# Hybrid transformer block: memory attention, linear recurrence, gated linear attention, gated FFN

A Trainium2 kernel in Tile, and a series of changes to it. Each change is traced through the code, then its result is given.

The kernel builds a program of units, most of them fetching one weight tile and running matmuls, with steps of other work woven between them. `split` writes a value as a float32r `hi` on ScalarE and the remainder `lo` on VectorE, and `mm3` accumulates hi·hi, hi·lo and lo·hi into a PSUM bank on TensorE. Most intermediates take a slot of tag "s", `NSLOT = 53` in all, which returns after the tile's last reader; most weights use tags "raw" (or "s" for the tiles of `load` in `seven`), "whi" and "wlo", prepared `AHEAD` units early. Memory attention, the linear recurrence and gated linear attention feed three gated branches whose sum goes on to the residual and the feed-forward part; `v_fast` and `g_fast` form their products by a seven-multiplication block scheme over shared sums in `hsum`. Data dependencies and slot releases, tracked from each tile's accesses, order the engines.

## The inputs

The reference program's inputs, by name, type and shape:

~~~text
x: float32 [1, 512, 1024]
mem: float32 [1, 256, 1024]
norm_mix: float32 [1, 1024]
w_in: float32 [1, 1024, 6928]
rnn_conv_w: float32 [1, 4, 768]
rnn_conv_b: float32 [1, 768]
rg_w_a: float32 [1, 8, 96, 96]
rg_b_a: float32 [1, 8, 96]
rg_w_x: float32 [1, 8, 96, 96]
rg_b_x: float32 [1, 8, 96]
rg_lambda: float32 [1, 768]
gla_w_decay: float32 [1, 16, 384]
gla_b_decay: float32 [1, 384]
gla_norm: float32 [1, 768]
mem_norm: float32 [1, 1024]
w_mem_kv: float32 [1, 1024, 1536]
w_branch: float32 [1, 3, 768, 1024]
w_out: float32 [1, 1024, 1024]
norm_ffn: float32 [1, 1024]
w_up: float32 [1, 1024, 6144]
ffn_conv_w: float32 [1, 3, 6144]
ffn_conv_b: float32 [1, 6144]
w_down: float32 [1, 3072, 1024]
final_norm: float32 [1024]
~~~

## The kernel

This version passes the check below. Parts that the changes do not touch are left out, as marked.

~~~python
from contextlib import ExitStack
import concourse.bass as bass
import concourse.tile as tile
from concourse import mybir
from concourse._compat import with_exitstack
from concourse.masks import make_identity
F32 = mybir.dt.float32
F32R = mybir.dt.float32r
BF16 = mybir.dt.bfloat16
I32 = mybir.dt.int32
U8 = mybir.dt.uint8
AF = mybir.ActivationFunctionType
ALU = mybir.AluOpType
AX = mybir.AxisListType
PSUM = bass.MemoryType.PSUM
P = 128
D = 1024
KD = D // P
S = 512
NT = S // P
MEM = 256
NMT = MEM // P
MIX = 768
NM = MIX // P
H = 4
DK = 96
DV = 192
CH = 64
LOW = 16
FF = 3072
NF = FF // P
EPS = 1e-6
LRU_C = 8.0
NSLOT = 53
NWB = 3
AHEAD = 2
BRANCHES = (2, 0, 1)
NRAW = 4
HT = S // 2
NWARM = 9
C_GMIX = 0
C_CONVW, C_CONVB, C_BA, C_BX, C_LAM = 8, 40, 48, 56, 64
C_BDEC, C_GNORM, C_FCW, C_FCB = 72, 76, 82, 226
C_GMEM = 274
NPAR = 282
NB = 8
HALF = D // 2
@with_exitstack
def trunk(ctx: ExitStack, tc: tile.TileContext, x, xT, mem, memT, par, wdecay, wch, wv, wg, wmk,
          wmv, wrg, wbr, wout, wup, wdown, wdown2, gffn, gfin, out):
    nc = tc.nc
    pool = lambda name, bufs, **kw: ctx.enter_context(tc.tile_pool(name=name, bufs=bufs, **kw))
# ... lines 53 to 60 left out
    def nm(s):
        uid[0] += 1
        return f"{s}_{uid[0]}"
    def fslot(shape=(P, S)):
        return apool.tile(list(shape), F32, tag="s", name=nm("f"))
    def rslot(shape=(P, S)):
        return apool.tile(list(shape), F32R, tag="s", name=nm("r"))
    def mslot(dt=F32, shape=(P, S)):
        return hpool.tile(list(shape), dt, tag="m", name=nm("m"), bufs=8)
    def bank(shape=(P, S)):
        return psm.tile(list(shape), F32, tag="mm", name=nm("mm"))
    def sbank(shape=(P, S)):
        return pss.tile(list(shape), F32, tag="sm", name=nm("sm"))
    def stat(n, p=P):
        return small.tile([p, n], F32, tag=f"st{n}", name=nm("st"), bufs=12)
    def split(hi, lo, src, eng=None):
        nc.scalar.activation(hi, src, AF.Copy)
        (eng or nc.vector).tensor_tensor(out=lo, in0=src, in1=hi.bitcast(F32), op=ALU.subtract)
    def mm3(ps, terms, first=True, last=True, more=False):
        seq = [p for a, b, c, d in terms for p in ((a, c), (a, d))] + [(b, c) for a, b, c, d in terms]
        for i, (l, r) in enumerate(seq):
            nc.tensor.matmul(ps, lhsT=l, rhs=r, start=first and i == 0,
                             stop=last and i == len(seq) - 1, skip_group_check=more)
# ... lines 84 to 95 left out
    def meansq(src, acc, width):
        junk = small.tile([P, src.shape[-1]], BF16, tag="junk", name=nm("junk"), bufs=2)
        nc.scalar.activation(junk, src, AF.Square, scale=width ** -0.5, accum_out=acc)
# ... lines 99 to 101 left out
    def unit(dram, n, fn, parts=1):
        w = {}
        i = sum(1 for k, *_ in prog if k == "unit")
        def ready():
            w["w"] = fetch(dram, n, parts)
            for h in behind.get(i, ()):
                h()
        prog.append(("unit", [(AHEAD, ready)], lambda: fn(w["w"])))
    def made_unit(pre, fn):
        prog.append(("unit", pre, fn))
    def step(fn):
        prog.append(("step", [], fn))
    def weave(units, steps, lead=0):
        done, m = 0, max(1, len(units) - lead)
        for i, u in enumerate(units):
            unit(*u)
            upto = len(steps) * max(0, i + 1 - lead) // m
            for s in steps[done:upto]:
                step(s)
            done = max(done, upto)
        for s in steps[done:]:
            step(s)
    def fetch(dram, n, parts):
        p = dram.shape[0]
        raw = wpool.tile([p, n], F32, tag="raw", name=nm("raw"), bufs=NRAW)
        loads.append(nc.sync.dma_start(raw, dram))
        if parts in (1, 3):
            hi = wpool.tile([p, n], F32R, tag="whi", name=nm("whi"))
            lo = wpool.tile([p, n], F32R, tag="wlo", name=nm("wlo"))
# ... lines 131 to 137 left out
        def w(j, m):
            q, r = divmod(j, m // 2)
            return tuple(a[:, r * n // m:(r + 1) * n // m] for a in ts[q])
# ... lines 141 to 154 left out
    HB = D // 2
    prm = const.tile([P, NPAR], F32, name="prm")
    nc.sync.dma_start(prm[:, :KD], par[:, :KD])
    ident = const.tile([P, P], F32, name="ident")
    make_identity(nc, ident)
    ones = const.tile([P, P], F32, name="ones")
    nc.gpsimd.memset(ones, 1.0)
    warm = const.tile([P, P], F32, name="warm")
# ... lines 163 to 167 left out
    def col(c, p=P):
        return prm[:p, c:c + 1]
    def add_square(acc, a):
        sq = fslot(a.shape)
        nc.scalar.activation(sq, a, AF.Square, scale=D ** -0.5)
        if acc is not None:
            nc.vector.tensor_tensor(out=sq, in0=sq, in1=acc, op=ALU.add)
        return sq
    def mean_square(acc, n):
        ps, v = sbank((P, n)), stat(n)
        for t in range(n):
            nc.tensor.matmul(ps[:, t:t + 1], lhsT=acc[:, t * P:(t + 1) * P], rhs=ones[:, 0:1], start=True, stop=True)
        nc.vector.tensor_scalar(out=v, in0=ps, scalar1=EPS, scalar2=None, op0=ALU.add)
        return v
    def row_bcast(rstd, n):
        rb = sbank((P, n * P))
        for t in range(n):
            dg = small.tile([P, P], F32, tag="dg", name=nm("dg"), bufs=2)
            nc.vector.tensor_scalar(out=dg, in0=ident, scalar1=rstd[:, t:t + 1], scalar2=None, op0=ALU.mult)
            nc.tensor.matmul(rb[:, t * P:(t + 1) * P], lhsT=ones, rhs=dg, start=True, stop=True)
        o = fslot((P, n * P))
        nc.scalar.activation(o, rb, AF.Copy)
        return o
    def channel_major(w, ks, rhs, lo=0, hi=S, ps=None):
        ps = bank() if ps is None else ps
        mm3(ps[:, lo:hi], [w(k, ks) + tuple(r[:, lo:hi] for r in rhs(k)) for k in range(ks)])
        return ps
    def token_units(dram, n, lhs, nt, evac, nk=4):
        pst = []
        def fn(i, w):
            if i == 0:
                pst.extend(bank((P, n)) for _ in range(nt))
            for t in range(nt):
                mm3(pst[t], [(*lhs(2 * i + j, t), *w(j, 2)) for j in range(2)], i == 0, i == nk - 1)
                if i == nk - 1:
                    evac(t, pst[t])
# ... lines 204 to 218 left out
    def seven(src, n, np, lhs, pre, read, far=AHEAD):
        raw, w, banks = {}, {}, {}
        def load(q, p):
            raw[q, p] = [fslot((P, n)) for _ in range(2)]
            for j in range(2):
                loads.append(nc.sync.dma_start(raw[q, p][j], src(q, p)[:, j, :]))
        def add(to, q, p):
            for j in range(2):
                nc.gpsimd.dma_start(raw[to, p][j], src(q, p)[:, j, :], accum_op=ALU.add)
        def direct(q, p):
            raw[q, p] = wpool.tile([P, 2, n], F32, tag="raw", name=nm("raw"), bufs=NRAW)
            loads.append(nc.sync.dma_start(raw[q, p], src(q, p)))
        def ready(key, q, p):
            hi = wpool.tile([P, 2, n], F32R, tag="whi", name=nm("whi"))
            lo = wpool.tile([P, 2, n], F32R, tag="wlo", name=nm("wlo"))
            if isinstance(raw[q, p], list):
                for j in range(2):
                    split(hi[:, j, :], lo[:, j, :], raw[q, p][j])
            else:
                split(hi, lo, raw.pop((q, p)))
            w[key, p] = hi, lo
        def run(key, p):
            ws = w.pop((key, p))
            b = key[0]
            for i in range(2):
                if key[1] == "1" and p == 0:
                    banks[b, i] = bank((P, n))
                mm3(banks[b, i], [(*lhs(key, p, j, i), ws[0][:, j, :], ws[1][:, j, :]) for j in range(2)],
                    key[1] == "1" and p == 0, p == np - 1, key[1] != "1")
                if p == np - 1:
                    read(key, i, banks[b, i])
        steps = {
            "a1": ("B11", [(6, lambda p: load("B11", p))]),
            "a2": ("B21", [(far, lambda p: direct("B21", p))]),
            "c1": ("B11", [(6, lambda p: add("B11", "B12", p))]),
            "c2": ("B22", [(far, lambda p: direct("B22", p))]),
            "b1": ("B11", [(6, lambda p: add("B11", "B22", p))]),
            "b2": ("B12", [(10, lambda p: load("B12", p)), (7, lambda p: add("B12", "B22", p))]),
            "b3": ("B11", [(6, lambda p: add("B11", "B21", p))]),
        }
        us = []
        for key, (q, before) in steps.items():
            for p in range(np):
                us.append(([(m, lambda f=f, p=p: f(p)) for m, f in before] +
                           [(AHEAD, lambda key=key, q=q, p=p: ready(key, q, p))] +
                           [(m, lambda f=f, p=p: f(p)) for m, f in pre.get(key, ())],
                           lambda key=key, p=p: run(key, p)))
        return us
    def blend(us, fast, steps=()):
        for i, u in enumerate(us):
            unit(*u)
            for l, f in ((fast, lambda v: made_unit(*v)), (steps, step)):
                for v in l[len(l) * i // len(us):len(l) * (i + 1) // len(us)]:
                    f(v)
    hh = hpool.tile([P, KD, S], F32R, name="hh", tag="hh")
    hl = hpool.tile([P, KD, S], F32R, name="hl", tag="hl")
    xs = {"T": [mslot() for _ in range(KD)], "r": []}
    def x_split(ks):
        for k in ks:
            r, g, src = (rslot(), rslot()), col(C_GMIX + k), xs["T"][k]
            nc.scalar.activation(r[0], src, AF.Copy, scale=g)
            nc.vector.scalar_tensor_tensor(out=r[1], in0=src, scalar=g, in1=r[0].bitcast(F32),
                                           op0=ALU.mult, op1=ALU.subtract)
            xs["r"].append(r)
    def x_squares(ks):
        for k in ks:
            xs["acc"] = add_square(xs.get("acc"), xs["T"][k])
    def x_rstd():
        xs["rstd"] = r = rsqrt(mean_square(xs.pop("acc"), NT))
        xs["sc"], xs["nsc"] = (const.tile([P, NT], F32, name=n) for n in ("xsc", "xnsc"))
        nc.vector.tensor_scalar(out=xs["sc"], in0=r, scalar1=DV ** -0.5, scalar2=None, op0=ALU.mult)
        nc.vector.tensor_scalar(out=xs["nsc"], in0=r, scalar1=-DV ** -0.5, scalar2=None, op0=ALU.mult)
    def x_bcast():
        xs["rb"] = row_bcast(xs["rstd"], NT)
    def x_norm(k):
        f = xs["T"][k]
        nc.vector.scalar_tensor_tensor(out=f, in0=f, scalar=col(C_GMIX + k), in1=xs["rb"], op0=ALU.mult, op1=ALU.mult)
        split(hh[:, k, :], hl[:, k, :], f)
    mq = []
    def queries(ps):
        r = (rslot(), rslot())
        split(*r, ps)
        mq.append(r)
    def start():
        raw = [wpool.tile([P, D], F32, tag="raw", name=nm("raw"), bufs=NRAW) for _ in range(2)]
        whi, wlo = ([wpool.tile([P, D], F32R, tag=t, name=nm(t)) for _ in range(2)] for t in ("whi", "wlo"))
        w = lambda a, u, k, n=1: a[u][:, k * P:(k + n) * P]
        for k in range(0, KD, 2):
            nc.sync.dma_start(xs["T"][k], xT[:, k, :])
            for u in range(2):
                nc.sync.dma_start(w(raw, u, k, 2), wch[u][:, k * P:(k + 2) * P])
            nc.sync.dma_start(xs["T"][k + 1], xT[:, k + 1, :])
            if k == 0:
                nc.sync.dma_start(prm[:, KD:], par[:, KD:])
        for k in range(0, KD, 2):
            x_split([k])
            for u in range(2):
                split(w(whi, u, k, 2), w(wlo, u, k, 2), w(raw, u, k, 2))
            x_split([k + 1])
        ps = [bank(), bank()]
        for q in range(0, KD, 2):
            seq = [(w(whi, u, k), xs["r"][k][j], u) for k in (q, q + 1) for u in range(2) for j in range(2)]
            seq += [(w(wlo, u, k), xs["r"][k][0], u) for k in (q, q + 1) for u in range(2)]
            for i, (a, b, u) in enumerate(seq):
                nc.tensor.matmul(ps[u], lhsT=a, rhs=b, start=q == 0 and i in (0, 2),
                                 stop=q == KD - 2 and i >= len(seq) - 2)
        x_squares(range(4))
        for p in ps:
            queries(p)
    step(start)
    qu = [(wch[i], D, lambda w: queries(channel_major(w, KD, lambda k: xs["r"][k]))) for i in range(2, NM)]
    xn = [lambda k=k: x_norm(k) for k in range(KD)]
    weave(qu[:1], [])
    behind[0] = [lambda: x_squares(range(4, KD))]
    weave(qu[1:2], [x_rstd])
    weave(qu[2:3], [lambda: mem_load(1), x_bcast])
    weave(qu[3:], xn[:2])
    mT = []
    mst = {}
    def mem_load(i):
        raw = wpool.tile([P, 4, MEM], F32, tag="raw", name=nm("raw"), bufs=NRAW)
        nc.sync.dma_start(raw, memT[:, 4 * i:4 * i + 4, :])
        def use():
            for j in range(4):
                r, g = rslot((P, 2, MEM)), col(C_GMEM + 4 * i + j)
                nc.scalar.activation(r[:, 0, :], raw[:, j, :], AF.Copy, scale=g)
                nc.vector.scalar_tensor_tensor(out=r[:, 1, :], in0=raw[:, j, :], scalar=g,
                                               in1=r[:, 0, :].bitcast(F32), op0=ALU.mult, op1=ALU.subtract)
                mT.append(r)
            for j in (0, 2):
                mst["acc"] = add_square(mst.get("acc"), raw[:, j:j + 2, :])
        use()
    def mem_rstd():
        with tc.high_priority():
            mem_rsqrt(mst.pop("acc"))
    def mem_rsqrt(acc):
        nc.vector.tensor_tensor(out=acc[:, 0, :], in0=acc[:, 0, :], in1=acc[:, 1, :], op=ALU.add)
        mst["r"] = rsqrt(mean_square(acc[:, 0, :], NMT))
    def mem_bcast():
        mst["rb"] = row_bcast(mst["r"], NMT)
    mk = []
    pending = []
    def key_unit(i):
        def fn(w):
            ps = bank((P, MEM))
            mm3(ps, [(*w(k, KD), mT[k][:, 0, :], mT[k][:, 1, :]) for k in range(KD)])
            pending.append((i, ps))
            while i >= 3 and pending:
                keys(*pending.pop(0))
        return wmk[i], D, fn
    def keys(i, ps):
        f = fslot((P, MEM))
        nc.vector.tensor_tensor(out=f, in0=ps, in1=mst["rb"], op=ALU.mult)
        halves = (slice(0, 64), slice(64, P)) if i % 3 == 1 else (slice(0, P),)
        for hf, rows in enumerate(halves):
            r = rslot((P, 2, MEM))
            if len(halves) == 2:
                nc.vector.memset(r[halves[1 - hf]].bitcast(F32), 0.0)
            split(r[rows, 0, :], r[rows, 1, :], f[rows])
            mk.append(r)
    mvp = []
    def mem_values():
        mvp.extend([[[mslot(F32R, (P, 2, 256)) for j in range(2)] for pr in range(2)] for t in range(NMT)])
        for t in range(NMT):
            for pr in range(2):
                for j in range(2):
                    nc.gpsimd.memset(mvp[t][pr][j][:, 0, DV:].bitcast(F32), 0.0)
    def value_units(pr):
        def evac(t, ps):
            hi, lo = (m[:, :, 0:DV] for m in mvp[t][pr])
            src, g = ps.rearrange("p (a b) -> p a b", a=2), mst["r"][:, t:t + 1]
            nc.scalar.activation(hi, src, AF.Copy, scale=g)
            nc.vector.scalar_tensor_tensor(out=lo, in0=src, scalar=g, in1=hi.bitcast(F32),
                                           op0=ALU.mult, op1=ALU.subtract)
        return token_units(wmv[pr], 2 * DV, lambda k, t: tuple(mT[k][:, j, t * P:(t + 1) * P] for j in range(2)),
                           NMT, evac)
    behind[2] = [lambda: mem_load(0)]
    vu = value_units(0) + value_units(1)
    step(mem_rstd)
    ku = [key_unit(i) for i in range(NM)]
    weave(ku[:3], xn[2:4])
    step(mem_bcast)
    weave(ku[3:], xn[4:6])
    weave(vu[:2], xn[6:] + [mem_values])
    weave(vu[2:], [])
    hT = lambda k, t: (hh[:, k, t * P:(t + 1) * P], hl[:, k, t * P:(t + 1) * P])
    def proj_in(i, evac):
        return wch[i], D, lambda w: evac(channel_major(w, KD, lambda k: (hh[:, k, :], hl[:, k, :])))
    xr = [None] * NB
    def conv(src, b):
        f = fslot((DK, S))
        nc.scalar.activation(f, src, AF.Identity, scale=col(C_CONVW + 24 + b, DK), bias=col(C_CONVB + b, DK))
        for j in (2, 1, 0):
            n = 3 - j
            nc.vector.scalar_tensor_tensor(out=f[:, n:], in0=src[:, :S - n], scalar=col(C_CONVW + 8 * j + b, DK),
                                           in1=f[:, n:], op0=ALU.mult, op1=ALU.add)
        xr[b] = f
    qs, ks, zr = [], [], []
    dpool = pool("spill", 1, space=bass.MemoryType.DRAM)
    qk = [dpool.tile([DK, S], F32, tag=f"qk{i}", name=nm("qk")) for i in range(2 * H)]
    def piece(ps, i):
        b, r = divmod(i, 3)
        if r == 0:
            zr.append(fslot((DK, S)))
        nc.scalar.activation(zr[b][32 * r:32 * r + 32, :], ps[DK:P], AF.Copy)
        if r == 2:
            conv(zr[b], 4 + b)
    def rnn_evac(ps, i):
        conv(ps[:DK], i)
        piece(ps, i)
    def qk_evac(ps, i):
        f = fslot()
        nc.scalar.activation(f[:DK], ps[:DK], AF.Copy, scale=DK ** -0.5 if i < 4 else 1.0)
        nc.gpsimd.dma_start(qk[i], f[:DK])
        piece(ps, 4 + i)
    oc = []
    def attention(pr):
        probs, PT = [], [[None] * NMT for _ in range(2)]
        def scores(t):
            ps = sbank((P, 2, MEM))
            tk = slice(t * P, (t + 1) * P)
            for j in range(2):
                mm3(ps[:, j, :], [(mq[m][0][:, tk], mq[m][1][:, tk], mk[n][:, 0, :], mk[n][:, 1, :])
                                  for m, n in ((3 * pr + j, 4 * pr + 2 * j), (3 * pr + j + 1, 4 * pr + 2 * j + 1))])
            mx, sm = stat(2), stat(2)
            nc.vector.tensor_reduce(out=mx, in_=ps, axis=AX.X, op=ALU.max)
            nc.vector.tensor_scalar(out=mx, in0=mx, scalar1=xs["nsc"][:, t:t + 1], scalar2=None, op0=ALU.mult)
            pb = fslot((P, 2, MEM))
            for j in range(2):
                nc.scalar.activation(pb[:, j, :], ps[:, j, :], AF.Exp, bias=mx[:, j:j + 1],
                                     scale=xs["sc"][:, t:t + 1],
                                     accum_out=sm[:, j:j + 1])
            nc.vector.reciprocal(sm, sm)
            for j in range(2):
                nc.vector.tensor_scalar(out=pb[:, j, :], in0=pb[:, j, :], scalar1=sm[:, j:j + 1], scalar2=None,
                                        op0=ALU.mult)
            probs.append(pb)
        def flip(j):
            for mt in range(NMT):
                pt = sbank()
                for t in range(NT):
                    nc.tensor.transpose(pt[:, t * P:(t + 1) * P], probs[t][:, j, mt * P:(mt + 1) * P], ident)
                PT[j][mt] = (rslot(), rslot())
                split(*PT[j][mt], pt)
        def values(i):
            ps = sbank()
            mm3(ps, [(*(m.rearrange("p a b -> p (a b)")[:, c:c + P] for m in mvp[mt][pr]), *PT[j][mt])
                     for c, j in (((0, 0),), ((128, 0), (192, 1)), ((320, 1),))[i] for mt in range(NMT)])
            r = (rslot(), rslot())
            split(*r, ps)
            oc.append(r)
        return [lambda t=t: scores(t) for t in range(NT)] + [lambda j=j: flip(j) for j in range(2)] + \
            [lambda i=i: values(i) for i in range(3)]
    weave([proj_in(6 + i, lambda ps, i=i: rnn_evac(ps, i)) for i in range(4)] +
          [proj_in(10 + i, lambda ps, i=i: qk_evac(ps, i)) for i in range(8)],
          attention(0) + attention(1))
    merged = []
    mr = []
    def branch(n, acts, d, gt=None):
        g = [gt]
        def gate(ps):
            g[0] = fslot()
            nc.scalar.activation(g[0], ps, AF.Sigmoid)
        def proj(w):
            pp = channel_major(w, NM, lambda k: acts[k])
            if n == BRANCHES[0]:
                merged.append(mslot())
                nc.vector.tensor_tensor(out=merged[d], in0=pp, in1=g[0], op=ALU.mult)
                return
            nc.vector.tensor_tensor(out=g[0], in0=pp, in1=g[0], op=ALU.mult)
            nc.vector.tensor_tensor(out=merged[d], in0=merged[d], in1=g[0], op=ALU.add)
            if n == BRANCHES[2]:
                r = (rslot(), rslot())
                split(*r, merged[d])
                mr.append(r)
        return [proj_in(18 + 8 * n + d, gate), (wbr[n, d], MIX, proj)]
    lsc, nsc = const.tile([P, NB], F32, name="lsc"), const.tile([P, NB], F32, name="nsc")
# ... lines 496 to 514 left out
    def lru_split(b):
        lru["x", b] = (rslot((DK, S)), rslot((DK, S)))
        split(*lru["x", b], xr[b])
    def lru_weights(g):
        return wrg[g], 8 * DK, lambda w: lru.__setitem__(("w", g), w), 2
# ... lines 520 to 535 left out
    def lru_square(b):
        a, w = lru["aw", b]
        nc.vector.tensor_tensor(out=w, in0=a, in1=a, op=ALU.mult)
        nc.vector.scalar_tensor_tensor(out=w, in0=w, scalar=1.0, in1=lru.pop((0, b)), op0=ALU.add, op1=ALU.mult)
    def lru_root(g):
        with tc.issue_after(lru["last"].ins):
            for i in range(4):
                w = lru["aw", 4 * g + i][1]
                nc.scalar.activation(w, w, AF.Sqrt)
    of = []
    def lru_scan(b):
# ... lines 547 to 556 left out
        for r in range(3):
# ... lines 558 to 561 left out
            nc.gpsimd.dma_start(of[t][o:o + 32, :], gi[32 * r:32 * r + 32, :])
    def lru_out(t):
        oa.append((rslot(), rslot()))
        split(*oa[t], of[t])
# ... lines 566 to 574 left out
    weave(b2[8:12], [s for p in zip(each(lru_scan, lo), each(lru_gates, hi)) for s in p])
    step(lambda: lru_decay(1))
    weave(b2[12:], each(lru_square, hi) + [lambda: lru_root(1)] + each(lru_scan, hi))
    HP = 2 * DV
    flat2 = lambda a: a.rearrange("p a b -> p (a b)")
    gla = {}
    vt = [[None, None] for _ in range(NT)]
    sg = [[None, None] for _ in range(NT)]
    chm = const.tile([DK, S], F32, name="chm")
    nc.gpsimd.memset(chm, 1.0)
    nc.gpsimd.memset(chm.rearrange("p (n c) -> p n c", c=P)[:, :, 0:1], 0.0)
    mki = const.tile([P, NT, P], U8, name="mki")
    def causal():
        msk = fslot((P, NT, P))
        nc.gpsimd.memset(msk, 1.0)
        nc.gpsimd.affine_select(out=msk, in_=msk, compare_op=ALU.is_ge, fill=0.0, base=0, pattern=[[0, NT], [1, P]],
                                channel_multiplier=-1)
        nc.vector.tensor_copy(mki, msk)
    hsum = {}
    def h_quarter(r, c, p):
        f = hsum["f", r, c, p] = fslot((P, 2, HT))
        a, b = (v[:, 4 * c - 4 + 2 * p:4 * c - 2 + 2 * p, (r - 1) * HT:r * HT].bitcast(F32) for v in (hh, hl))
        nc.vector.tensor_tensor(out=f, in0=a, in1=b, op=ALU.add)
        return f
    def h_ready(key, p):
        a, hsum[key, p] = hsum[key, p], (rslot((P, 2, HT)), rslot((P, 2, HT)))
        split(*hsum[key, p], a)
    def h_sum1(p):
        a, b = h_quarter(2, 1, p), h_quarter(2, 2, p)
        hsum["c1", p] = b
        nc.vector.tensor_tensor(out=b, in0=a, in1=b, op=ALU.subtract)
    def h_sum4(p):
        tt = nc.vector.tensor_tensor
        a, b, s3, s1 = h_quarter(1, 1, p), h_quarter(1, 2, p), hsum["f", 2, 1, p], hsum["f", 2, 2, p]
        tt(out=s3, in0=a, in1=s3, op=ALU.subtract)
        tt(out=a, in0=s1, in1=a, op=ALU.subtract)
        tt(out=b, in0=b, in1=a, op=ALU.add)
        hsum["c2", p], hsum["b1", p], hsum["b2", p] = b, a, s3
    def h_lhs(key, p, j, i):
        tk = slice(i * P, (i + 1) * P)
        if (key, p) in hsum:
            return tuple(a[:, j, tk] for a in hsum[key, p])
        k = 2 * p + j + (4 if key in ("a2", "b3") else 0)
        t = 2 + i if key == "b3" else i
        return hh[:, k, t * P:(t + 1) * P], hl[:, k, t * P:(t + 1) * P]
    def v_read(key, i, ps):
        tt = nc.vector.tensor_tensor
        z = ps[:, :HP]
        if key == "a1":
            if i == 0:
                gla["zd"] = fslot((P, NT, LOW))
            gla["k", i] = fslot((P, HP + LOW))
            nc.scalar.activation(gla["k", i], ps, AF.Copy)
        elif key == "a2":
            vt[i][0] = fslot((P, 2, DV))
            nc.scalar.activation(flat2(vt[i][0]), z, AF.Copy)
            nc.vector.tensor_copy(gla["zd"][:, i, :], ps[:, HP:])
        elif key in ("c1", "c2"):
            t = i + 2 if key == "c1" else i
            vt[t][1] = fslot((P, 2, DV))
            tt(out=flat2(vt[t][1]), in0=z, in1=gla["k", i][:, :HP], op=ALU.subtract)
        elif key in ("b1", "b2"):
            d = flat2(vt[i if key == "b1" else i + 2][1])
            tt(out=d, in0=d, in1=z, op=ALU.subtract)
        else:
            vt[2 + i][0] = fslot((P, 2, DV))
            k = gla.pop(("k", i))
            tt(out=flat2(vt[2 + i][0]), in0=k[:, :HP], in1=z, op=ALU.add)
            tt(out=gla["zd"][:, 2 + i, :], in0=k[:, HP:], in1=ps[:, HP:], op=ALU.add)
    def silu(t, hp):
        z = gla.pop(("z", t, hp))
        s = fslot((P, 2, DV))
        nc.scalar.activation(flat2(s), z, AF.Sigmoid)
        nc.vector.tensor_tensor(out=flat2(s), in0=flat2(s), in1=z, op=ALU.mult)
        sg[t][hp] = s
    def g_read(key, i, z):
        tt = nc.vector.tensor_tensor
        if key in ("a1", "a2"):
            d = gla[("g", i) if key == "a1" else ("z", i, 0)] = fslot((P, HP))
            nc.scalar.activation(d, z, AF.Copy)
        elif key in ("c1", "c2"):
            d = gla["z", i + 2 if key == "c1" else i, 1] = fslot((P, HP))
            tt(out=d, in0=z, in1=gla["g", i], op=ALU.subtract)
        elif key in ("b1", "b2"):
            d = gla["z", i if key == "b1" else i + 2, 1]
            tt(out=d, in0=d, in1=z, op=ALU.subtract)
        else:
            d = gla["z", i + 2, 0] = gla.pop(("g", i))
            tt(out=d, in0=d, in1=z, op=ALU.add)
    def v_fast():
        pre = {k: [(2, lambda p, k=k: h_ready(k, p))] for k in ("c1", "c2", "b1", "b2")}
        pre["c1"].append((7, h_sum1))
        pre["c2"].append((7, h_sum4))
        return seven(lambda q, p: wv[p, int(q[1]) - 1, int(q[2]) - 1], HP + LOW, 2, h_lhs,
                     pre, v_read, 4)
    def g_fast():
        return seven(lambda q, p: wg[p, int(q[1]) - 1, int(q[2]) - 1], HP, 2, h_lhs, {}, g_read, 4)
    def decay_in():
        wy = fslot((LOW, H, DK))
        nc.sync.dma_start(wy, wdecay)
        pz = sbank((LOW, S))
        for t in range(NT):
            nc.tensor.transpose(pz[:, t * P:(t + 1) * P], gla["zd"][:, t, :], ident)
        zd, wyr = (rslot((LOW, S)), rslot((LOW, S))), (rslot((LOW, H, DK)), rslot((LOW, H, DK)))
        split(*zd, pz)
        split(*wyr, wy)
        gla["z"] = zd, wyr
    ea, gc = [], []
    def qk_back():
        for i in range(2 * H):
            f = fslot()
            nc.gpsimd.dma_start(f[:DK], qk[i])
            (qs if i < 4 else ks).append(f)
    def decay_logit(h):
        zd, wyr = gla["z"]
        ps = sbank((DK, S))
        mm3(ps, [(wyr[0][:, h, :], wyr[1][:, h, :], zd[0], zd[1])])
        b = col(C_BDEC + h, DK)
        f, m = fslot((DK, S)), fslot((DK, S))
        nc.scalar.activation(f, ps, AF.Abs, bias=b)
        nc.vector.tensor_scalar(out=m, in0=ps, scalar1=b, scalar2=0.0, op0=ALU.add, op1=ALU.min)
        ea.append(f)
        gc.append(m)
    def decay_log():
        for h in range(H):
            last = nc.scalar.activation(ea[h], ea[h], AF.Exp, scale=-1.0)
        with tc.issue_after(last.ins):
            for h in range(H):
                gla["last"] = nc.scalar.activation(ea[h], ea[h], AF.Ln, bias=1.0)
    IG = 1.0 / 16.0
    dec = const.tile([DK, H, NT], F32, name="dec")
    qi = []
    by_chunk = lambda a: a.rearrange("p (n c) -> p n c", c=P)
    at = lambda a, i: by_chunk(a)[:, :, i:i + 1].broadcast_to([DK, NT, P])
    def decay_sum(h):
        nc.vector.tensor_tensor(out=gc[h], in0=gc[h], in1=ea[h], op=ALU.subtract)
        g = ea[h]
        nc.vector.tensor_tensor_scan(out=g, data0=chm, data1=gc[h], initial=0.0, op0=ALU.mult, op1=ALU.add)
        nc.vector.tensor_tensor(out=by_chunk(gc[h]), in0=at(g, P - 1), in1=by_chunk(g), op=ALU.subtract)
    def decay_apply(h):
        g = ea[h]
        m, e, q2 = fslot((DK, S)), fslot((DK, S)), fslot((DK, S))
        nc.vector.tensor_tensor(out=by_chunk(m), in0=by_chunk(g), in1=at(g, CH - 1), op=ALU.subtract)
        with tc.issue_after(gla["last"].ins):
            nc.scalar.activation(gc[h], gc[h], AF.Exp, scale=IG)
            nc.scalar.activation(q2, g, AF.Exp, scale=IG)
            nc.scalar.activation(e, m, AF.Exp, scale=IG)
            nc.scalar.activation(m, m, AF.Exp, scale=-IG)
        nc.vector.tensor_tensor(out=gc[h], in0=gc[h], in1=ks[h][:DK], op=ALU.mult)
        nc.vector.tensor_copy(dec[:, h, :], by_chunk(q2)[:, :, P - 1])
        nc.vector.tensor_tensor(out=q2, in0=q2, in1=qs[h][:DK], op=ALU.mult)
        qi.append(q2)
        nc.vector.tensor_tensor(out=qs[h][:DK], in0=qs[h][:DK], in1=e, op=ALU.mult)
        nc.vector.tensor_tensor(out=ks[h][:DK], in0=ks[h][:DK], in1=m, op=ALU.mult)
    kt = []
    def k_end(t):
        ps = sbank((P, H, DK))
        for h in range(H):
            nc.tensor.transpose(ps[:, h, :], gc[h][:, t * P:(t + 1) * P], ident[:DK, :DK])
        kt.append(fslot((P, H, DK)))
        nc.scalar.activation(kt[t], ps, AF.Copy)
    sT = []
    def intra(h):
        ps = sbank((P, NT, P))
        for t in range(NT):
            tk = slice(t * P, (t + 1) * P)
            nc.tensor.matmul(ps[:, t, :], lhsT=ks[h][:DK, tk], rhs=qs[h][:DK, tk], start=True, stop=True)
        f = fslot((P, NT, P))
        nc.gpsimd.memset(f, 0.0)
        nc.vector.copy_predicated(f, mki, ps)
        sT.append(f)
    states = [[None] * NT for _ in range(2)]
    def state(n, hp):
        st = states[hp][n + 1] = fslot((DK, 2, DV))
        ps = sbank((DK, 2, DV))
        for j in range(2):
            nc.tensor.matmul(ps[:, j, :], lhsT=kt[n][:, 2 * hp + j, :], rhs=vt[n][hp][:, j, :],
                             start=True, stop=True)
        if n == 0:
            nc.vector.tensor_copy(st, ps)
            return
        for j in range(2):
            nc.vector.scalar_tensor_tensor(out=st[:, j, :], in0=states[hp][n][:, j, :],
                                           scalar=dec[:, 2 * hp + j, n:n + 1], in1=ps[:, j, :],
                                           op0=ALU.mult, op1=ALU.add)
    def gla_out(t, hp):
        ps = sbank((P, 2, DV))
        for j in range(2):
            h = 2 * hp + j
            nc.tensor.matmul(ps[:, j, :], lhsT=sT[h][:, t, :], rhs=vt[t][hp][:, j, :], start=True, stop=t == 0)
            if t:
                nc.tensor.matmul(ps[:, j, :], lhsT=qi[h][:, t * P:(t + 1) * P], rhs=states[hp][t][:, j, :],
                                 start=False, stop=True)
        o = fslot((P, 2, DV))
        nc.vector.tensor_copy(o, ps)
        if t == 0:
            gla["ss", hp] = stat(2 * NT)
        for j in range(2):
            meansq(o[:, j, :], gla["ss", hp][:, 2 * t + j:2 * t + j + 1], DV)
        gla["o", t, hp] = o
    def gla_norm(hp):
        tot = stat(2 * NT)
        nc.vector.tensor_scalar(out=tot, in0=gla["ss", hp], scalar1=EPS, scalar2=None, op0=ALU.add)
        y = rsqrt(tot)
        for t in range(NT):
            o = gla.pop(("o", t, hp))
            for j in range(2):
                g = sg[t][hp][:, j, :]
                nc.vector.scalar_tensor_tensor(out=g, in0=o[:, j, :], scalar=y[:, 2 * t + j:2 * t + j + 1], in1=g,
                                               op0=ALU.mult, op1=ALU.mult)
    ob = []
    def gla_flip(m):
        pt = sbank()
        for t in range(NT):
            nc.tensor.transpose(pt[:, t * P:(t + 1) * P], flat2(sg[t][m // 3])[:, (m % 3) * P:(m % 3 + 1) * P], ident)
        hi, lo = rslot(), rslot()
        gn = col(C_GNORM + m)
        nc.scalar.activation(hi, pt, AF.Copy, scale=gn)
        nc.vector.scalar_tensor_tensor(out=lo, in0=pt, scalar=gn, in1=hi.bitcast(F32), op0=ALU.mult, op1=ALU.subtract)
        ob.append((hi, lo))
    step(causal)
    gates = {}
    def hold(n, d):
        def evac(ps):
            gates[n, d] = fslot()
            nc.scalar.activation(gates[n, d], ps, AF.Sigmoid)
        return proj_in(18 + 8 * n + d, evac)
    def held(n, acts, d):
        return wbr[n, d], MIX, lambda w: branch(n, acts, d, gates.pop((n, d)))[1][2](w)
    g0, p0 = [hold(0, d) for d in range(KD)], [held(0, oa, d) for d in range(KD)]
    g1 = [hold(1, d) for d in range(KD)]
    tiles, heads = range(NT), range(H)
    blend(g0[:2] + p0[:1] + g0[2:3] + p0[1:3] + g0[3:4], v_fast() + g_fast(), each(lru_out, range(NM)) + [lambda: None] * 15)
    weave(g0[4:], [decay_in] + each(decay_logit, heads) + [decay_log] + each(decay_sum, heads))
    weave(p0[3:], [qk_back] + each(decay_apply, heads))
    for u, steps in zip(g1, (
            each(k_end, tiles),
            each(intra, heads) + [lambda t=t: silu(t, 0) for t in tiles],
            [lambda n=n, hp=hp: state(n, hp) for n in range(2) for hp in range(2)],
            [lambda t=t: silu(t, 1) for t in tiles] + [lambda hp=hp: state(2, hp) for hp in range(2)] +
            [lambda t=t: gla_out(t, 0) for t in range(2)],
            [lambda t=t: gla_out(t, 0) for t in range(2, 4)] + [lambda t=t: gla_out(t, 1) for t in range(2)],
            [lambda: gla_norm(0)] + [lambda t=t: gla_out(t, 1) for t in range(2, 4)],
            each(gla_flip, range(3)) + [lambda: gla_norm(1)],
            each(gla_flip, range(3, 6)))):
        weave([u], steps)
    weave([held(1, ob, d) for d in range(KD)], [])
    x2 = [[None, None] for _ in range(NT)]
    def residual(j):
        for t in range(NT):
            x2[t][j] = mslot()
            nc.sync.dma_start(x2[t][j], x[t * P:(t + 1) * P, j * HB:(j + 1) * HB])
    gb = {}
    def gain_rows(src):
        for j in range(2):
            gb[j] = fslot()
            with tc.issue_after(loads[-1].ins):
                nc.sync.dma_start(gb[j], src[:, j * HB:(j + 1) * HB])
    msq = {}
    def down_units(wd, acts, after, between=None, left=None, nk=4):
        def evac(t, ps, c):
            nc.vector.tensor_tensor(out=x2[t][c], in0=x2[t][c], in1=ps, op=ALU.add)
            if c == 0:
                msq[t] = stat(2)
            meansq(x2[t][c], msq[t][:, c:c + 1], D)
            if c == 1:
                after(t)
            elif left is not None:
                left(t)
        lhs = lambda k, t: tuple(a[:, t * P:(t + 1) * P] for a in acts[k])
        add = lambda c: lambda t, ps: evac(t, ps, c)
        return token_units(wd[0], HB, lhs, NT, add(0), nk) + token_held(wd[1], HB, lhs, NT, add(1), between, nk)
    def rstd(t):
        tot, ss = stat(1), msq.pop(t)
        nc.vector.scalar_tensor_tensor(out=tot, in0=ss[:, 0:1], scalar=EPS, in1=ss[:, 1:2], op0=ALU.add, op1=ALU.add)
        return rsqrt(tot)
    def normed(t, j, y):
        xn = fslot()
        nc.vector.scalar_tensor_tensor(out=xn, in0=x2[t][j], scalar=y, in1=gb[j],
                                       op0=ALU.mult, op1=ALU.mult)
        return xn
    h2 = {}
    def norm2(t):
        y = rstd(t)
        h2["xn", t] = [normed(t, j, y) for j in range(2)]
    def norm2_flip(t):
        if t == 0:
            h2["h"] = hpool.tile([P, KD, S], F32R, name="h2h", tag="hh")
            h2["l"] = hpool.tile([P, KD, S], F32R, name="h2l", tag="hl")
        xn = h2.pop(("xn", t))
        for g in range(2):
            pt = sbank((P, 4, P))
            for k in range(4):
                nc.tensor.transpose(pt[:, k, :], xn[g][:, k * P:(k + 1) * P], ident)
# ... lines 869 to 876 left out
    def up_evac(ps, f):
        a = fslot()
        nc.scalar.activation(a, ps, AF.Identity, scale=col(C_FCW + 96 + f), bias=col(C_FCB + f))
        for j in (1, 2):
            nc.vector.scalar_tensor_tensor(out=a[:, j:], in0=ps[:, :S - j], scalar=col(C_FCW + 48 * (2 - j) + f),
                                           in1=a[:, j:], op0=ALU.mult, op1=ALU.add)
        return a
    uph = {}
    def up_done(ps, i, half, keep):
        uph[half] = up_evac(ps, NF * half + i)
        if half:
            a, b = uph[0], uph[1]
            nc.scalar.activation(a, a, AF.Gelu_apprx_tanh)
            nc.vector.tensor_tensor(out=a, in0=a, in1=b, op=ALU.mult)
            keep(a)
    def up_units(tiles, keep, early=0):
        us = []
        first = []
# ... lines 895 to 911 left out
    def down_fast(at, np, acts, first, last):
        a_in, a_sp = {}, {}
        def sums(p):
            A = {}
# ... lines 916 to 928 left out
        def sum4(p):
            a_in["c2", p] = a_in["a1", p]
            for j in range(2):
                nc.vector.tensor_tensor(out=a_in["a1", p][j], in0=a_in["a2", p][j], in1=a_in["b1", p][:, j, :],
                                        op=ALU.add)
# ... lines 934 to 942 left out
        def put(t, c, src, op=ALU.add):
            nc.vector.tensor_tensor(out=x2[t][c], in0=x2[t][c], in1=src, op=op)
# ... lines 945 to 965 left out
    def final_left(t):
        b = stat(1)
        nc.vector.tensor_scalar(out=b, in0=msq[t][:, 0:1], scalar1=EPS, scalar2=None, op0=ALU.add)
        xg = fslot()
        nc.gpsimd.tensor_tensor(out=xg, in0=x2[t][0], in1=gb[0], op=ALU.mult)
        lefts[t] = b, xg
# ... lines 972 to 988 left out
    acts = [[] for _ in range(3)]
    def halves(a):
        r = (rslot(), rslot())
        split(*r, a)
        acts[2].append(r)
# ... lines 994 to 999 left out
def _layouts(np, v):
    f = {k: np.asarray(a, dtype=np.float32) for k, a in v.items()}
    x, mem = f["x"][0], f["mem"][0]
    def rows(a):
        return a.reshape(a.shape[0] // P, P, a.shape[1]).transpose(1, 0, 2)
    def chan(a):
        n = a.shape[1] // P
        return rows(a).reshape(P, -1, n, P).transpose(2, 0, 1, 3).reshape(n, P, -1)
    def tok(a, c):
        n = a.shape[1] // c
        return rows(a).reshape(P, 4, 2, n, c).transpose(3, 1, 0, 2, 4).reshape(n, 4, P, 2 * c)
    def quarters(a):
        c = a.shape[1] // 2
        return a.reshape(2, 2, 2, P, 2, c).transpose(1, 0, 4, 3, 2, 5)
    def cols(a):
        return a.reshape(-1, P).T
# ... lines 1016 to 1022 left out
    def blocks(a):
        return a.reshape(NB, DK).T
# ... lines 1025 to 1054 left out
def kernel(**inputs):
# ... lines 1056 to 1060 left out
    for name, a in _layouts(np, inputs).items():
        a = np.ascontiguousarray(a)
        arrays[f"in_{name}"] = a
        args.append(nc.dram_tensor(f"in_{name}", a.shape, F32, kind="ExternalInput").ap())
    args.append(nc.dram_tensor("out", (S, D), F32, kind="ExternalOutput").ap())
# ... lines 1066 to 1070 left out
~~~

## The check

Each version is built for the chip and then run in the instruction-level simulator with its race detector on. The run must end, and the outputs must be finite and agree with the reference within bounds. A version can fail by a data race (a PSUM bank conflict among them), a semaphore race, a deadlock, NaN or inf, wrong values, a read of memory that it has not written, or a refusal by the build. The simulator fills memory that was never written with NaN and refuses most reads of bytes that still belong to an earlier tile. Tile gives a tile its slot at its first write; tiles of one tag take their slots in the order in which the code first writes them, while other ready work may be reordered; a deadlock over slots is found when the kernel is built.

## Change 1, to the kernel above

~~~diff
--- before.py
+++ after.py
@@ -27,6 +27,7 @@
 DV = 192
 CH = 64
 LOW = 16
+KZ = 5 * LOW
 FF = 3072
 NF = FF // P
 EPS = 1e-6
@@ -297,7 +298,12 @@
     mq = []
     def queries(ps):
         r = (rslot(), rslot())
-        split(*r, ps)
+        if len(mq) % 3 == 1:
+            for q, own, other in zip(r, (slice(0, 64), slice(64, P)), (slice(64, P), slice(0, 64))):
+                nc.scalar.activation(q[own], ps[own], AF.Copy)
+                nc.vector.tensor_tensor(out=q[other], in0=ps[own], in1=q[own].bitcast(F32), op=ALU.subtract)
+        else:
+            split(*r, ps)
         mq.append(r)
     def start():
         raw = [wpool.tile([P, D], F32, tag="raw", name=nm("raw"), bufs=NRAW) for _ in range(2)]
@@ -369,12 +375,16 @@
     def keys(i, ps):
         f = fslot((P, MEM))
         nc.vector.tensor_tensor(out=f, in0=ps, in1=mst["rb"], op=ALU.mult)
-        halves = (slice(0, 64), slice(64, P)) if i % 3 == 1 else (slice(0, P),)
-        for hf, rows in enumerate(halves):
+        if i % 3 != 1:
             r = rslot((P, 2, MEM))
-            if len(halves) == 2:
-                nc.vector.memset(r[halves[1 - hf]].bitcast(F32), 0.0)
-            split(r[rows, 0, :], r[rows, 1, :], f[rows])
+            split(r[:, 0, :], r[:, 1, :], f)
+            mk.append(r)
+            return
+        for own, other in ((slice(0, 64), slice(64, P)), (slice(64, P), slice(0, 64))):
+            r = rslot((P, 2, MEM))
+            nc.gpsimd.memset(r[other, 1, :].bitcast(F32), 0.0)
+            split(r[own, 0, :], r[own, 1, :], f[own])
+            nc.scalar.activation(r[other, 0, :], f[own], AF.Copy)
             mk.append(r)
     mvp = []
     def mem_values():
@@ -622,13 +632,15 @@
         z = ps[:, :HP]
         if key == "a1":
             if i == 0:
-                gla["zd"] = fslot((P, NT, LOW))
+                gla["zd"] = fslot((P, NT, KZ))
+                nc.gpsimd.memset(gla["zd"], 0.0)
             gla["k", i] = fslot((P, HP + LOW))
             nc.scalar.activation(gla["k", i], ps, AF.Copy)
         elif key == "a2":
             vt[i][0] = fslot((P, 2, DV))
             nc.scalar.activation(flat2(vt[i][0]), z, AF.Copy)
-            nc.vector.tensor_copy(gla["zd"][:, i, :], ps[:, HP:])
+            for c in range(0, KZ, 2 * LOW):
+                nc.vector.tensor_copy(gla["zd"][:, i, c:c + LOW], ps[:, HP:])
         elif key in ("c1", "c2"):
             t = i + 2 if key == "c1" else i
             vt[t][1] = fslot((P, 2, DV))
@@ -640,7 +652,8 @@
             vt[2 + i][0] = fslot((P, 2, DV))
             k = gla.pop(("k", i))
             tt(out=flat2(vt[2 + i][0]), in0=k[:, :HP], in1=z, op=ALU.add)
-            tt(out=gla["zd"][:, 2 + i, :], in0=k[:, HP:], in1=ps[:, HP:], op=ALU.add)
+            for c in range(0, KZ, 2 * LOW):
+                tt(out=gla["zd"][:, 2 + i, c:c + LOW], in0=k[:, HP:], in1=ps[:, HP:], op=ALU.add)
     def silu(t, hp):
         z = gla.pop(("z", t, hp))
         s = fslot((P, 2, DV))
@@ -669,16 +682,23 @@
                      pre, v_read, 4)
     def g_fast():
         return seven(lambda q, p: wg[p, int(q[1]) - 1, int(q[2]) - 1], HP, 2, h_lhs, {}, g_read, 4)
+    def decay_weights():
+        wy = fslot((KZ, H, DK))
+        nc.gpsimd.memset(wy, 0.0)
+        for c in range(0, KZ, 2 * LOW):
+            nc.sync.dma_start(wy[c:c + LOW], wdecay)
+        r = gla["wy"] = rslot((KZ, H, DK))
+        nc.scalar.activation(r, wy, AF.Copy)
+        lo = slice(4 * LOW, KZ)
+        nc.vector.tensor_tensor(out=r[lo], in0=wy[lo], in1=r[lo].bitcast(F32), op=ALU.subtract)
     def decay_in():
-        wy = fslot((LOW, H, DK))
-        nc.sync.dma_start(wy, wdecay)
-        pz = sbank((LOW, S))
+        pz = sbank((KZ, S))
         for t in range(NT):
             nc.tensor.transpose(pz[:, t * P:(t + 1) * P], gla["zd"][:, t, :], ident)
-        zd, wyr = (rslot((LOW, S)), rslot((LOW, S))), (rslot((LOW, H, DK)), rslot((LOW, H, DK)))
-        split(*zd, pz)
-        split(*wyr, wy)
-        gla["z"] = zd, wyr
+        z = gla["z"] = rslot((KZ, S))
+        nc.scalar.activation(z, pz, AF.Copy)
+        lo = slice(2 * LOW, 3 * LOW)
+        nc.vector.tensor_tensor(out=z[lo], in0=pz[lo], in1=z[lo].bitcast(F32), op=ALU.subtract)
     ea, gc = [], []
     def qk_back():
         for i in range(2 * H):
@@ -686,9 +706,8 @@
             nc.gpsimd.dma_start(f[:DK], qk[i])
             (qs if i < 4 else ks).append(f)
     def decay_logit(h):
-        zd, wyr = gla["z"]
         ps = sbank((DK, S))
-        mm3(ps, [(wyr[0][:, h, :], wyr[1][:, h, :], zd[0], zd[1])])
+        nc.tensor.matmul(ps, lhsT=gla["wy"][:, h, :], rhs=gla["z"], start=True, stop=True)
         b = col(C_BDEC + h, DK)
         f, m = fslot((DK, S)), fslot((DK, S))
         nc.scalar.activation(f, ps, AF.Abs, bias=b)
@@ -793,6 +812,7 @@
         nc.vector.scalar_tensor_tensor(out=lo, in0=pt, scalar=gn, in1=hi.bitcast(F32), op0=ALU.mult, op1=ALU.subtract)
         ob.append((hi, lo))
     step(causal)
+    step(decay_weights)
     gates = {}
     def hold(n, d):
         def evac(ps):
~~~

The change stores hi and lo halves of every third query in swapped partition halves, copies key hi parts into the other half, and folds the decay product into one 80-row matmul. Two things are to be checked: whether the unchanged `mm3` call in `scores` pairs each part of `mq[3 * pr + 1]` with its matching rows of `mk`, and whether `gla["z"]` and `gla["wy"]` align their three blocks and hold zeros between them.

`queries` runs once per block, so `len(mq) % 3 == 1` selects `mq[1]` and `mq[4]`. In `mq[1]`, `r[0]` holds head 0's 64 channels, hi in rows 0:64 and lo in 64:128; `r[1]` holds head 1's, hi in 64:128 and lo in 0:64. `mk[1]` has head 0's key hi in both halves of part 0, and lo over zeros in part 1. The unchanged `mm3` issues `(a, c)`, `(a, d)` and `(b, c)`. For head 0 the first two already sum hi·hi, lo·hi and hi·lo. Then `(b, c)` adds `mq[1][1]` times `mk[1][:, 0, :]`, which is head 1's query against head 0's keys. For head 1, `a` is `mq[1][0]`, head 0's query, against `mk[2]`; only `(b, c)` belongs.

`gla["z"]` has hi, lo, hi at rows 0, 32 and 64, and `gla["wy"]` has hi, hi, lo there. Both come from zeroed tiles, so rows 16:32 and 48:64 add nothing; this place holds.

A full-sized foreign product over 64 channels therefore enters every head's scores before `AF.Exp`, and the attention output is wrong.

Verdict: it gives wrong values.

Result: the version gave wrong values.

~~~text
output 0 (1, 512, 1024): relative error 5.404e-01 (under 2e-2 is asked for); farthest at (0, 47, 220): 36.42908477783203 for -37.7000617980957
~~~

## Change 2, to the kernel above

~~~diff
--- before.py
+++ after.py
@@ -704,15 +704,13 @@
     IG = 1.0 / 16.0
     dec = const.tile([DK, H, NT], F32, name="dec")
     qi = []
-    by_chunk = lambda a: a.rearrange("p (n c) -> p n c", c=P)
-    at = lambda a, i: by_chunk(a)[:, :, i:i + 1].broadcast_to([DK, NT, P])
-    def decay_sum(h):
+    def decay_apply(h):
+        by_chunk = lambda a: a.rearrange("p (n c) -> p n c", c=P)
+        at = lambda a, i: by_chunk(a)[:, :, i:i + 1].broadcast_to([DK, NT, P])
         nc.vector.tensor_tensor(out=gc[h], in0=gc[h], in1=ea[h], op=ALU.subtract)
         g = ea[h]
         nc.vector.tensor_tensor_scan(out=g, data0=chm, data1=gc[h], initial=0.0, op0=ALU.mult, op1=ALU.add)
         nc.vector.tensor_tensor(out=by_chunk(gc[h]), in0=at(g, P - 1), in1=by_chunk(g), op=ALU.subtract)
-    def decay_apply(h):
-        g = ea[h]
         m, e, q2 = fslot((DK, S)), fslot((DK, S)), fslot((DK, S))
         nc.vector.tensor_tensor(out=by_chunk(m), in0=by_chunk(g), in1=at(g, CH - 1), op=ALU.subtract)
         with tc.issue_after(gla["last"].ins):
@@ -802,21 +800,21 @@
     def held(n, acts, d):
         return wbr[n, d], MIX, lambda w: branch(n, acts, d, gates.pop((n, d)))[1][2](w)
     g0, p0 = [hold(0, d) for d in range(KD)], [held(0, oa, d) for d in range(KD)]
-    g1 = [hold(1, d) for d in range(KD)]
     tiles, heads = range(NT), range(H)
-    blend(g0[:2] + p0[:1] + g0[2:3] + p0[1:3] + g0[3:4], v_fast() + g_fast(), each(lru_out, range(NM)) + [lambda: None] * 15)
-    weave(g0[4:], [decay_in] + each(decay_logit, heads) + [decay_log] + each(decay_sum, heads))
-    weave(p0[3:], [qk_back] + each(decay_apply, heads))
-    for u, steps in zip(g1, (
+    blend(g0[:6], v_fast(), each(lru_out, range(NM)))
+    weave(g0[6:], [decay_in, qk_back] + each(decay_logit, heads))
+    blend(p0[:6], g_fast(), [decay_log] + each(decay_apply, heads))
+    for u, steps in zip(p0[6:] + [hold(1, d) for d in range(KD)], (
             each(k_end, tiles),
-            each(intra, heads) + [lambda t=t: silu(t, 0) for t in tiles],
+            each(intra, range(2)),
+            each(intra, range(2, 4)) + [lambda t=t: silu(t, 0) for t in tiles],
             [lambda n=n, hp=hp: state(n, hp) for n in range(2) for hp in range(2)],
-            [lambda t=t: silu(t, 1) for t in tiles] + [lambda hp=hp: state(2, hp) for hp in range(2)] +
-            [lambda t=t: gla_out(t, 0) for t in range(2)],
-            [lambda t=t: gla_out(t, 0) for t in range(2, 4)] + [lambda t=t: gla_out(t, 1) for t in range(2)],
-            [lambda: gla_norm(0)] + [lambda t=t: gla_out(t, 1) for t in range(2, 4)],
-            each(gla_flip, range(3)) + [lambda: gla_norm(1)],
-            each(gla_flip, range(3, 6)))):
+            [lambda t=t: silu(t, 1) for t in tiles] + [lambda hp=hp: state(2, hp) for hp in range(2)],
+            [lambda t=t: gla_out(t, 0) for t in tiles],
+            [lambda: gla_norm(0)] + [lambda t=t: gla_out(t, 1) for t in tiles],
+            [lambda: gla_norm(1)] + each(gla_flip, range(2)),
+            each(gla_flip, range(2, 4)),
+            each(gla_flip, range(4, 6)))):
         weave([u], steps)
     weave([held(1, ob, d) for d in range(KD)], [])
     x2 = [[None, None] for _ in range(NT)]
~~~

The change merges `decay_sum` into `decay_apply` and reorders the gated-attention section, so that `g_fast` runs beside `p0` after `decay_in`, `qk_back` and the logits. Two things are to be checked: whether the tiles of tag "s" live at once fit the `NSLOT` slots in the new first-write order, and whether every moved step is traced after the steps that fill `gla`, `qs`, `ks`, `gc` and `sg` for it.

`h_lhs` hands `v_fast` and `g_fast` the same `hsum` pairs, so four keys by two `p` keep 16 tiles until `g_fast`. Written before `m` of `decay_logit(0)` and still owing a reader: those 16, `oa` 12, `vt` 8, seven gates, `qs` and `ks` 8, four split tiles of `decay_in`, four `B11` tiles loaded ahead, and `f`. That is 60 against 53.

Later work can return seven: `p0[0]` to `p0[2]` end three gates, and `g_fast`'s `c1` matmuls end four sum tiles. All 53 stay held. `a2` and `c2` wait for `g_read` to read the `a1` and `c1` banks, but those reads first write "s" tiles whose turn follows `m`. Two `a2` weights and one `c2` weight fill the `NWB = 3` slots of "whi", so `p0[3]` never gets weights and frees no gate. Head 3's logit, last reader of the `decay_in` tiles, waits for a bank that heads 0 to 2 keep for their unwritten `m`; even if it ran, its four slots would fall short of the eight tiles that `g0[7]` and the four heads still have to write. The circle is closed.

The trace order itself holds: `decay_in` precedes the logits, `qk_back` and `decay_log` precede `decay_apply`, and `silu` follows `g_fast`.

Verdict: it deadlocks.

Result: the version deadlocked.

~~~text
DeadlockException: Deadlock detected!
Tile m_943_4651 (needed by I-4652, InstDMACopy from kernel.py::824) is waiting for a slot of tag 'm' of pool 'hpool' (bufs=8); all of that tag's slots are held by m_365_1867, m_385_1955, m_410_2055, m_424_2129, m_443_2213, m_465_2309, m_490_2409, m_499_2483.
Tile sm_659_3227 (needed by I-3228, InstMatmult from kernel.py::82) is waiting for a slot of tag 'sm' of pool 'pss' (bufs=3); all of that tag's slots are held by sm_646_3170, sm_653_3211, sm_656_3219.
Tile whi_700_3444 (needed by I-3446, InstActivation from kernel.py::77) is waiting for a slot of tag 'whi' of pool 'wpool' (bufs=3); all of that tag's slots are held by whi_672_3288, whi_676_3310, whi_692_3418.
[cut]
~~~

## Change 3, to the kernel above

~~~diff
--- before.py
+++ after.py
@@ -27,6 +27,7 @@
 DV = 192
 CH = 64
 LOW = 16
+KZ = 5 * LOW
 FF = 3072
 NF = FF // P
 EPS = 1e-6
@@ -297,7 +298,12 @@
     mq = []
     def queries(ps):
         r = (rslot(), rslot())
-        split(*r, ps)
+        if len(mq) % 3 == 1:
+            for q, own, other in zip(r, (slice(0, 64), slice(64, P)), (slice(64, P), slice(0, 64))):
+                nc.scalar.activation(q[own], ps[own], AF.Copy)
+                nc.vector.tensor_tensor(out=q[other], in0=ps[own], in1=q[own].bitcast(F32), op=ALU.subtract)
+        else:
+            split(*r, ps)
         mq.append(r)
     def start():
         raw = [wpool.tile([P, D], F32, tag="raw", name=nm("raw"), bufs=NRAW) for _ in range(2)]
@@ -369,12 +375,16 @@
     def keys(i, ps):
         f = fslot((P, MEM))
         nc.vector.tensor_tensor(out=f, in0=ps, in1=mst["rb"], op=ALU.mult)
-        halves = (slice(0, 64), slice(64, P)) if i % 3 == 1 else (slice(0, P),)
-        for hf, rows in enumerate(halves):
+        if i % 3 != 1:
             r = rslot((P, 2, MEM))
-            if len(halves) == 2:
-                nc.vector.memset(r[halves[1 - hf]].bitcast(F32), 0.0)
-            split(r[rows, 0, :], r[rows, 1, :], f[rows])
+            split(r[:, 0, :], r[:, 1, :], f)
+            mk.append(r)
+            return
+        for own, other in ((slice(0, 64), slice(64, P)), (slice(64, P), slice(0, 64))):
+            r = rslot((P, 2, MEM))
+            nc.gpsimd.memset(r[other, 1, :].bitcast(F32), 0.0)
+            split(r[own, 0, :], r[own, 1, :], f[own])
+            nc.scalar.activation(r[other, 0, :], f[own], AF.Copy)
             mk.append(r)
     mvp = []
     def mem_values():
@@ -438,8 +448,11 @@
             ps = sbank((P, 2, MEM))
             tk = slice(t * P, (t + 1) * P)
             for j in range(2):
-                mm3(ps[:, j, :], [(mq[m][0][:, tk], mq[m][1][:, tk], mk[n][:, 0, :], mk[n][:, 1, :])
-                                  for m, n in ((3 * pr + j, 4 * pr + 2 * j), (3 * pr + j + 1, 4 * pr + 2 * j + 1))])
+                m, n = 3 * pr + 2 * j, 4 * pr + 3 * j
+                mm3(ps[:, j, :], [(mq[m][0][:, tk], mq[m][1][:, tk], mk[n][:, 0, :], mk[n][:, 1, :])], True, False)
+                q, k = mq[3 * pr + 1][j], mk[4 * pr + 1 + j]
+                for i in range(2):
+                    nc.tensor.matmul(ps[:, j, :], lhsT=q[:, tk], rhs=k[:, i, :], start=False, stop=i == 1)
             mx, sm = stat(2), stat(2)
             nc.vector.tensor_reduce(out=mx, in_=ps, axis=AX.X, op=ALU.max)
             nc.vector.tensor_scalar(out=mx, in0=mx, scalar1=xs["nsc"][:, t:t + 1], scalar2=None, op0=ALU.mult)
@@ -622,13 +635,15 @@
         z = ps[:, :HP]
         if key == "a1":
             if i == 0:
-                gla["zd"] = fslot((P, NT, LOW))
+                gla["zd"] = fslot((P, NT, KZ))
+                nc.gpsimd.memset(gla["zd"], 0.0)
             gla["k", i] = fslot((P, HP + LOW))
             nc.scalar.activation(gla["k", i], ps, AF.Copy)
         elif key == "a2":
             vt[i][0] = fslot((P, 2, DV))
             nc.scalar.activation(flat2(vt[i][0]), z, AF.Copy)
-            nc.vector.tensor_copy(gla["zd"][:, i, :], ps[:, HP:])
+            for c in range(0, KZ, 2 * LOW):
+                nc.vector.tensor_copy(gla["zd"][:, i, c:c + LOW], ps[:, HP:])
         elif key in ("c1", "c2"):
             t = i + 2 if key == "c1" else i
             vt[t][1] = fslot((P, 2, DV))
@@ -640,7 +655,8 @@
             vt[2 + i][0] = fslot((P, 2, DV))
             k = gla.pop(("k", i))
             tt(out=flat2(vt[2 + i][0]), in0=k[:, :HP], in1=z, op=ALU.add)
-            tt(out=gla["zd"][:, 2 + i, :], in0=k[:, HP:], in1=ps[:, HP:], op=ALU.add)
+            for c in range(0, KZ, 2 * LOW):
+                tt(out=gla["zd"][:, 2 + i, c:c + LOW], in0=k[:, HP:], in1=ps[:, HP:], op=ALU.add)
     def silu(t, hp):
         z = gla.pop(("z", t, hp))
         s = fslot((P, 2, DV))
@@ -669,16 +685,23 @@
                      pre, v_read, 4)
     def g_fast():
         return seven(lambda q, p: wg[p, int(q[1]) - 1, int(q[2]) - 1], HP, 2, h_lhs, {}, g_read, 4)
+    def decay_weights():
+        wy = fslot((KZ, H, DK))
+        nc.gpsimd.memset(wy, 0.0)
+        for c in range(0, KZ, 2 * LOW):
+            nc.sync.dma_start(wy[c:c + LOW], wdecay)
+        r = gla["wy"] = rslot((KZ, H, DK))
+        nc.scalar.activation(r, wy, AF.Copy)
+        lo = slice(4 * LOW, KZ)
+        nc.vector.tensor_tensor(out=r[lo], in0=wy[lo], in1=r[lo].bitcast(F32), op=ALU.subtract)
     def decay_in():
-        wy = fslot((LOW, H, DK))
-        nc.sync.dma_start(wy, wdecay)
-        pz = sbank((LOW, S))
+        pz = sbank((KZ, S))
         for t in range(NT):
             nc.tensor.transpose(pz[:, t * P:(t + 1) * P], gla["zd"][:, t, :], ident)
-        zd, wyr = (rslot((LOW, S)), rslot((LOW, S))), (rslot((LOW, H, DK)), rslot((LOW, H, DK)))
-        split(*zd, pz)
-        split(*wyr, wy)
-        gla["z"] = zd, wyr
+        z = gla["z"] = rslot((KZ, S))
+        nc.scalar.activation(z, pz, AF.Copy)
+        lo = slice(2 * LOW, 3 * LOW)
+        nc.vector.tensor_tensor(out=z[lo], in0=pz[lo], in1=z[lo].bitcast(F32), op=ALU.subtract)
     ea, gc = [], []
     def qk_back():
         for i in range(2 * H):
@@ -686,9 +709,8 @@
             nc.gpsimd.dma_start(f[:DK], qk[i])
             (qs if i < 4 else ks).append(f)
     def decay_logit(h):
-        zd, wyr = gla["z"]
         ps = sbank((DK, S))
-        mm3(ps, [(wyr[0][:, h, :], wyr[1][:, h, :], zd[0], zd[1])])
+        nc.tensor.matmul(ps, lhsT=gla["wy"][:, h, :], rhs=gla["z"], start=True, stop=True)
         b = col(C_BDEC + h, DK)
         f, m = fslot((DK, S)), fslot((DK, S))
         nc.scalar.activation(f, ps, AF.Abs, bias=b)
@@ -793,6 +815,7 @@
         nc.vector.scalar_tensor_tensor(out=lo, in0=pt, scalar=gn, in1=hi.bitcast(F32), op0=ALU.mult, op1=ALU.subtract)
         ob.append((hi, lo))
     step(causal)
+    step(decay_weights)
     gates = {}
     def hold(n, d):
         def evac(ps):
~~~

The change packs hi and lo parts of shared query and key blocks across partition halves, gives `scores` two matmuls for them, and makes each decay logit one 80-row matmul. Two things are to be checked: whether the matmuls of `mq[3 * pr + 1][j]` with `mk[4 * pr + 1 + j]` sum exactly the three products of head `j`, and whether the slot `decay_weights` holds early leaves enough of tag "s".

`mq[3 * pr + 1][0]` has head 0's hi in rows 0:64 and lo in 64:128. `mk[4 * pr + 1]` has key hi in both halves of part 0; part 1 has lo in 0:64 and the `memset` zeros in 64:128. Part 0 gives hi·hi + lo·hi and part 1 gives hi·lo + 0. For `j = 1` both tiles are mirrored, with the same three products. Every row is written before it is read. `mm3(..., True, False)` opens the group and `stop=i == 1` closes it, so head 0's group ends before head 1's `start` clears bits in the shared bank.

`gla["wy"]` lives from `decay_weights` to `decay_logit(3)`. The fullest point of that span comes just before `g_fast`'s `c1`: `oa` 12, `vt` 8, shared `hsum` pairs 16, `B11` and `B12` 8, `gla["g", i]` 2, `gla["z", i, 0]` 2, `gla["zd"]` 1, one gate. That is 50, and `gla["wy"]` makes 51 of 53.

`decay_in` then takes one new slot where five were taken. Its rows 0, 32 and 64 multiply hi·hi, lo·hi and hi·lo, with zeros between.

Verdict: it passes the check.

Result: the version passed the check.

## Change 4, to the kernel above

~~~diff
--- before.py
+++ after.py
@@ -438,8 +438,11 @@
             ps = sbank((P, 2, MEM))
             tk = slice(t * P, (t + 1) * P)
             for j in range(2):
-                mm3(ps[:, j, :], [(mq[m][0][:, tk], mq[m][1][:, tk], mk[n][:, 0, :], mk[n][:, 1, :])
-                                  for m, n in ((3 * pr + j, 4 * pr + 2 * j), (3 * pr + j + 1, 4 * pr + 2 * j + 1))])
+                m, n = 3 * pr + 2 * j, 4 * pr + 3 * j
+                mm3(ps[:, j, :], [(mq[m][0][:, tk], mq[m][1][:, tk], mk[n][:, 0, :], mk[n][:, 1, :])], True, False)
+                q, k = mq[3 * pr + 1][j], mk[4 * pr + 1 + j]
+                for i in range(2):
+                    nc.tensor.matmul(ps[:, j, :], lhsT=q[:, tk], rhs=k[:, i, :], start=False, stop=i == 1)
             mx, sm = stat(2), stat(2)
             nc.vector.tensor_reduce(out=mx, in_=ps, axis=AX.X, op=ALU.max)
             nc.vector.tensor_scalar(out=mx, in0=mx, scalar1=xs["nsc"][:, t:t + 1], scalar2=None, op0=ALU.mult)
~~~

The change makes `scores` handle the query block shared by two heads with two plain matmuls per head, using `mq[3 * pr + 1][j]` in place of an `mm3` term. Two things are to be checked: whether `mq[3 * pr + 1][j]`, as `queries` writes it, holds both hi and lo of head `j` against the rows `keys` fills, and whether the `start` and `stop` flags keep one accumulation group per `ps[:, j, :]`.

`queries` still runs `split(*r, ps)`, so `mq[3 * pr + 1][0]` is the hi of all 128 rows and `mq[3 * pr + 1][1]` is the lo of all 128 rows. `keys` gives `mk[4 * pr + 1]` values in rows 0:64 and `mk[4 * pr + 2]` values in rows 64:128, with zeros elsewhere in both parts. For `j = 0` the two matmuls sum hi·hi and hi·lo over rows 0:64, and lose only lo·hi. For `j = 1`, `q` is the lo tile, so rows 64:128 give lo·hi and lo·lo. The leading hi·hi and the hi·lo of head 1's shared 64 channels are never formed.

`mm3(..., True, False)` issues three matmuls, the first with `start`; the two that follow use `start=False`, and the second has `stop`. That is one group of five per `ps[:, j, :]`, and group 0 ends before group 1 opens in the same bank, so its sums stand. This place holds.

The second head of each `pr` thus scores with 128 of its 192 channels plus rounding remainders, and its probabilities are wrong.

Verdict: it gives wrong values.

Result: the version gave wrong values.

~~~text
output 0 (1, 512, 1024): relative error 4.031e-01 (under 2e-2 is asked for); farthest at (0, 472, 766): -11.733441352844238 for 45.38513946533203
~~~
